# A change to a kernel

A Trainium2 kernel in raw Bass. Each change is traced through the code before it is run; then its result is given, and at the end why.

## The inputs

From the reference program:

~~~python
D_MODEL = 1024
BATCH = 1
SEQ = 512
DEPTH = 1
ROPE_THETA = 500000.0
NORM_EPS = 1e-6
BLOCK_Q = 128
MLA_HEADS = 8
MLA_NOPE_DIM = 64
MLA_ROPE_DIM = 32
MLA_QK_DIM = MLA_NOPE_DIM + MLA_ROPE_DIM
MLA_V_DIM = 64
MLA_Q_RANK = 384
MLA_KV_RANK = 256
MLA_WIDTH = MLA_HEADS * MLA_V_DIM
DIFF_HEADS = 4
DIFF_HEAD_DIM = 64
DIFF_V_DIM = 2 * DIFF_HEAD_DIM
DIFF_ROT_DIM = DIFF_HEAD_DIM // 4
DIFF_QK_WIDTH = DIFF_HEADS * 2 * DIFF_HEAD_DIM
DIFF_WIDTH = DIFF_HEADS * DIFF_V_DIM
N_BRANCHES = 2
IN_SIZES = (MLA_Q_RANK, MLA_KV_RANK, MLA_ROPE_DIM, DIFF_QK_WIDTH, DIFF_QK_WIDTH, DIFF_WIDTH, N_BRANCHES * D_MODEL)
IN_WIDTH = MLA_Q_RANK + MLA_KV_RANK + MLA_ROPE_DIM + 2 * DIFF_QK_WIDTH + DIFF_WIDTH + N_BRANCHES * D_MODEL
FFN_HIDDEN = ((-(-8 * D_MODEL // 3) + 255) // 256) * 256
CHUNK = 64
EPS = 1e-6
ATT_HEADS = 16
ATT_KV_HEADS = 2
HEAD_DIM = 64
ATT_GROUP = ATT_HEADS // ATT_KV_HEADS
ATT_WIDTH = ATT_HEADS * HEAD_DIM
KV_WIDTH = ATT_KV_HEADS * HEAD_DIM
def setup_inputs(seed=0):
    out = dict(first_inputs(seed))
    for name, value in second_inputs(seed + 1).items():
        if name != "x":
            out[name + "_2"] = value
    return out
def setup_inputs(seed=0):
    import zlib
    import numpy as np
    out = dict(_drawn_inputs(seed))
    spreads = {}
    factors = {'norm_mix_g': 3.063,
     'b_gate': 3.195,
     'mla_q_norm_g': 8.0,
     'mla_kv_norm_g': 8.0,
     'diff_lambda_k1': 8.0,
     'diff_lambda_q2': 8.0,
     'diff_subln_g': 6.647,
     'norm_ffn_g': 3.972,
     'norm_final_g': 2.842,
     'norm_g_2': 3.021,
     'b_merge_2': 24.562,
     'att_sinks_2': 64.0,
     'sg_b_2': 2.905,
     'sg_ln_g_2': 8.0,
     'sg_ln_b_2': 29.666}
    for name, (base, spread) in spreads.items():
        noise = np.random.default_rng([zlib.crc32(name.encode()), seed]).standard_normal(out[name].shape)
        drawn = base * np.exp(spread * noise) if base else spread * noise
        out[name] = __import__('jax').numpy.asarray(drawn.astype(out[name].dtype))
    for name, factor in factors.items():
        out[name] = (out[name] * factor).astype(out[name].dtype)
    return out
~~~

## The kernel

This version passes the check below. Parts that the changes do not touch are left out, as marked.

~~~python
import math
from contextlib import ExitStack
import concourse.bass as bass
from concourse import mybir
ALU = mybir.AluOpType
ACT = mybir.ActivationFunctionType
AX = mybir.AxisListType
F32 = mybir.dt.float32
F32R = mybir.dt.float32r
I32 = mybir.dt.int32
P = 128
S = 512
TT = S // P
D = 1024
KD = D // P
UNIT = 2048
EPS = 1e-6
NEG = -1e30
MH, MN, MR, MV = 8, 64, 32, 64
MQ = MN + MR
QR, KVR = 384, 256
LAT = QR + KVR + MR
DH, DD, DV = 4, 64, 128
FF = 2816
KF = FF // P
LAMBDA_INIT = 0.8 - 0.6 * math.exp(0.0)
AH, AG, AD = 16, 2, 64
CHUNK = 64
ROWS = [("norm_mix_g", 8), ("b_gate", 16), ("mla_q_norm_g", 3), ("mla_kv_norm_g", 2), ("diff_subln_g", 1),
# ... lines 30 to 33 left out
NROWS = sum(c for _, c in ROWS)
COUNTS = [("lat", 3), ("dv", 2), ("qn", 2), ("qp", 1), ("kn", 2), ("mv", 1), ("dk", 2), ("dq", 2),
# ... lines 36 to 43 left out
NU = _u
DOWN_K = (2, 4, 4, 4, 4, 4)
WIDE = {"lat": 2, "mv": 1, "dv": 2, "out": 2, "down": 6, "vs": 2, "wo": 2}
GROUP, PLACE, FULL = [], [], {}
_g = _first = 0
for _n, _c in COUNTS:
    for _i in range(_c):
        _per = 0 if (_n, _i) == ("lat", 2) else WIDE.get(_n, 0)
        _at = _i % _per if _per else 0
        GROUP.append(_g)
# ... lines 54 to 61 left out
def group_of(u):
    return GROUP[u]
def window_head(i, e):
    return 4 * (i // 2) + i % 2 + 2 * e
ACT_FREED = ([group_of(U0[n]) + i for n in ("dk", "dq") for i in range(2)]
# ... lines 67 to 69 left out
             + [group_of(U0[n]) + i for n in ("za", "ga", "gs") for i in range(4)])
LAG = 3
class Stream:
    def __init__(self, first, per, weights):
        self.first, self.per = first, per
        total, begins = sum(per), [sum(per[:i]) for i in range(len(per))]
        self.cuts = [total * sum(weights[:p]) // sum(weights) for p in range(len(weights) + 1)]
        def step_of(n):
            return next(p for p in range(len(weights)) if self.cuts[p + 1] > n)
        self.begins = begins
        self.banks = {}
        self.starts = {}
        for i, (n0, n) in enumerate(zip(begins, per)):
            self.starts.setdefault(step_of(n0), []).append(first + i)
            for m in range(2):
                self.banks.setdefault(step_of(n0 + (m + 1) * n // 2 - 1) + 1, []).append((first + i, m))
    def started(self, p):
        return self.starts.get(p, ())
    def pieces(self, p):
        a, b = self.cuts[p], self.cuts[p + 1]
        return [(self.first + i, max(a, n0) - n0, min(b, n0 + n) - n0)
                for i, (n0, n) in enumerate(zip(self.begins, self.per)) if a < b and n0 < b and a < n0 + n]
MLA_STEPS = 4 * MH + LAG
MLA_STREAM = Stream(U0["dk"], [48] * 4, [0, 0, 1] + [2] * (MLA_STEPS - 3))
DIFF_STEPS = 4 * DH + LAG + 4
DIFF_STREAM = Stream(U0["gate_m"] + 1, [24, 48, 24, 48, 24, 48, 24, 48],
                     [2] * 4 * DH + [4] * LAG + [5, 5, 5, 0])
WIN_PIECES = 32
WIN_STEPS = WIN_PIECES + LAG + 2
WIN_STREAM = Stream(U0["zs"], [48] * 4, [1] * WIN_STEPS)
def act_freed(g, m):
    return 2 * sum(a < g for a in ACT_FREED) + m + 1
def dve_freed(g, m):
    return 2 * (g - sum(a < g for a in ACT_FREED)) + m + 1
def scaled_when(t, n, by_dve, by_act):
    d, a = 3 * (n - 1), 2 * (n - 1)
    return (((by_dve, d + 1),), ((by_act, a + 1),), ((by_dve, d + 2),), ((by_dve, d + 3), (by_act, a + 2)))[t]
def freed(u, m):
    return dve_freed(group_of(u) + m // 2, m % 2)
def first_full(g):
    return FULL[g, 0][1]
def build(nc, A):
    with ExitStack() as ctx:
        def sem(name):
            return ctx.enter_context(nc.semaphore(name))
        def sems(names):
            return [sem(n) for n in names.split()]
        def keep(name, shape, dt=F32):
            return ctx.enter_context(nc.sbuf_tensor(name, shape, dt))
        def overlay(*tensors):
            with ExitStack() as sub:
                return [sub.enter_context(nc.sbuf_tensor(n, s, d)) for n, s, d in tensors]
# ... lines 122 to 140 left out
        (x_in, x_sc, rows, lamv, pos_i, pos_i2, pos_f, rt) = overlay(
            ("x_in", [P, TT, D], F32), ("x_sc", [P, TT, D], F32), ("rows", [P, P], F32), ("lamv", [P, 4, DD], F32),
            ("pos_i", [P, S], I32), ("pos_i2", [P, S], I32), ("pos_f", [P, 2, S], F32), ("rt", [P, 4, S], F32))
        (qm, km, vm, dk, dv, om_hi, om_lo, prob, qd) = overlay(
            ("qm", [P, MH, S], F32), ("km", [P, MH, S], F32), ("vm", [P, TT, MH * MV], F32), ("dk", [P, DH, S], F32),
            ("dv", [P, TT, S], F32), ("om_hi", [P, 4, S], F32R), ("om_lo", [P, 4, S], F32R), ("prob", [P, 4, S], F32),
            ("qd", [P, 2 * DH, S], F32R))
        (kd_hi, kd_lo, gates, _, od) = overlay(
            ("kd_hi", [P, 2 * DH, S], F32R), ("kd_lo", [P, 2 * DH, S], F32R), ("gates", [P, 8, S], F32),
            ("pad_od", [P, 16, S], F32), ("od", [P, DH, 2, S], F32R))
        (gates_b,) = overlay(("gates_b", [P, 8, S], F32))
# ... lines 152 to 157 left out
        with ExitStack() as b2:
            def b2keep(name, shape, dt=F32):
                return b2.enter_context(nc.sbuf_tensor(name, shape, dt))
            def b2share(*tensors):
                with ExitStack() as sub:
                    return [sub.enter_context(nc.sbuf_tensor(n, s, d)) for n, s, d in tensors]
# ... lines 164 to 177 left out
        ps_mm = ctx.enter_context(nc.psum_tensor("ps_mm", [P, 4, S], F32))
        ps_s = ctx.enter_context(nc.psum_tensor("ps_s", [P, 2, S], F32))
        ps_t = ctx.enter_context(nc.psum_tensor("ps_t", [P, S], F32))
        ps_o = ctx.enter_context(nc.psum_tensor("ps_o", [P, S], F32))
        def side_bank(k):
            return (ps_s[:, 0, :], ps_s[:, 1, :], ps_t[:, :], ps_o[:, :])[k % 4]
        at = [0]
        def cut(n):
            at[0] += n
            assert at[0] <= 384
            return small[:, at[0] - n:at[0]]
# ... lines 189 to 215 left out
        nope_kept, qp_roped, q_spread = sems("nope_kept qp_roped q_spread")
        d_swapped, d_roped, qd_hi_made, qd_lo_made, kd_hi_made, kd_lo_made = sems(
            "d_swapped d_roped qd_hi_made qd_lo_made kd_hi_made kd_lo_made")
        (s_full, max_made, exp_made, p_ready, t_full, pt_made, pv_done, o_hi_made, o_free) = sems(
            "s_full max_made exp_made p_ready t_full pt_made pv_done o_hi_made o_free")
        (diff_s_full, diff_max_made, diff_exp_made, diff_p_ready, diff_t_full, diff_pt_made, diff_pv_done,
         diff_rinv_made) = sems(
# ... lines 223 to 238 left out
        def chunks(ap):
            return ap.rearrange("a (k p) n -> p (a k) n", p=P)
# ... lines 241 to 246 left out
        C_DQ, C_DK, C_DV = LAT, LAT + 512, LAT + 1024
        C_G = LAT + 1536
        C2 = {"q2": 0, "kv2": 1024, "za": 1280, "u2": 2304, "vs": 3328, "zs": 4352, "ga": 5376, "gs": 6400}
        def unit_source(u):
# ... lines 251 to 254 left out
            def wide(m, c, at, ks=(4, 4)):
                k0 = sum(ks[:at])
                return m[:, k0:k0 + ks[at], c:c + 512], ks[at], 512
# ... lines 258 to 282 left out
            if name in ("dq", "dk"):
                b = {"dq": C_DQ, "dk": C_DK}[name]
                return w_in[:, :, b + c0:b + c0 + w], 8, w
            if name == "mrg_d":
# ... lines 287 to 291 left out
        def slot(t, s, k, w):
            return t[:, s, 0:k * w].rearrange("p (k n) -> p k n", k=k)
        block = ctx.enter_context(nc.Block())
        @block.sync
        def _(sp):
            def load(u, s, src, k, w):
                dst = slot(stage, s, k, w)
                if len(src.shape) == 4:
                    dst = dst.rearrange("p k (h e) -> p k h e", h=src.shape[2])
                    for kk in range(k):
                        sp.dma_start(dst[:, kk], src[:, kk]).then_inc(w_landed[s], 16)
                else:
                    sp.dma_start(dst, src).then_inc(w_landed[s], 16)
            def straight(u):
                if u >= 2:
                    sp.wait_ge(w_lo_made, u - 1)
                load(u, u % 2, *unit_source(u))
# ... lines 309 to 317 left out
            for i, name in enumerate(("diff_lambda_q1", "diff_lambda_k1", "diff_lambda_q2", "diff_lambda_k2")):
                sp.dma_start(lamv[:, i, :], A[name].broadcast_to([P, DD])).then_inc(lam_landed, 16)
            sp.dma_start(sinkb, A["att_sinks_2"].broadcast_to([P, AH])).then_inc(sink_landed, 16)
            for u in range(1, U0["out"]):
# ... lines 322 to 362 left out
        def landed_count(u):
            def dmas(v):
                return 3 if U0["qn"] <= v < U0["kn"] else 2 if U0["kn"] <= v < U0["dk"] else 1
            return 16 * sum(dmas(v) for v in range(u % 2, u + 1, 2))
        @block.gpsimd
        def _(pool):
# ... lines 369 to 384 left out
            G = nc.gpsimd
            linked = [4]
            def linked_after(ins):
                linked[0] += 1
                ins.then_inc(pool_chain, 1)
                pool.wait_ge(pool_chain, linked[0])
            for n in range(2 * DH):
                dst = dk[:, n, :] if n < DH else dq[:, n % 2, :]
                t = tmp[:, n % 2, :]
                pool.wait_ge(d_swapped, n + 1)
# ... lines 395 to 416 left out
        def _(act):
            def hi(u):
                s = u % 2
                src, k, w = unit_source(u)
                act.wait_ge(w_landed[s], landed_count(u))
                if u >= 2:
                    act.wait_ge(w_used, u - 1)
                nc.scalar.activation(w_hi[:, s, 0:k * w], stage[:, s, 0:k * w], ACT.Copy).then_inc(w_hi_made, 1)
            def bank(u, b):
                g, m = group_of(u) + b // 2, b % 2
                by, count = FULL[g, m]
                if by == "first":
                    act.wait_ge(first_bank_full, count)
                else:
                    act.wait_ge(w_used, count)
                return ps_mm[:, 2 * (g % 2) + m, :]
            def hi_half(u, h):
                s = u % 2
                src, k, w = unit_source(u)
                act.wait_ge(w_landed[s], landed_count(u))
                if u >= 2:
                    act.wait_ge(w_used, u - 1)
                n = k * w // 2
                ins = nc.scalar.activation(w_hi[:, s, h * n:(h + 1) * n], stage[:, s, h * n:(h + 1) * n], ACT.Copy)
                if h:
                    ins.then_inc(w_hi_made, 1)
            def squares(src, out, acc, signal):
                nc.scalar.activation(out, src, ACT.Square, accum_out=acc).then_inc(signal, 1)
            def norm_hi_chunk(row, base, k):
                act.wait_ge(norm_turned, base + k + 1)
                nc.scalar.activation(act_hi[:, k, :], side_bank(k), ACT.Copy,
                                     scale=col[:, ROW0[row] + k:ROW0[row] + k + 1]).then_inc(norm_hi, 1)
            def norm_hi_chunks(row, base):
                for k in range(KD):
                    norm_hi_chunk(row, base, k)
            def gate_bank(u, m, c):
                nc.scalar.activation((gates, gates_b)[c // 8][:, c % 8, :], bank(u, m), ACT.Tanh, scale=0.5,
                                     bias=hcol[:, ROW0["b_gate"] + c:ROW0["b_gate"] + c + 1]).then_inc(bank_free_act, 1)
            def diff_bank(u, m):
                n = 2 * (u - U0["dk"]) + m
                if n < DH:
                    nc.scalar.activation(dk[:, n, :], bank(u, m), ACT.Copy).then_inc(bank_free_act, 1)
                else:
                    if n >= DH + 2:
                        act.wait_ge(qd_lo_made, 2 * (n - DH - 1))
                    nc.scalar.activation(dq[:, n % 2, :], bank(u, m), ACT.Copy, scale=DD ** -0.5
                                         ).then_inc(bank_free_act, 1)
            def diff_q_hi(hd):
                act.wait_ge(d_roped, DH + hd + 1)
                for e in range(2):
                    rr = slice(e * DD, e * DD + DD)
                    nc.scalar.activation(qd[rr, 2 * hd + e, :], dq[rr, hd % 2, :], ACT.Copy).then_inc(qd_hi_made, 1)
            def diff_k_hi(hd):
                act.wait_ge(d_roped, hd + 1)
                act.wait_ge(s_full, 4 * MH)
                for e in range(2):
                    for half in range(2):
                        nc.scalar.activation(kd_hi[half * DD:half * DD + DD, 2 * hd + e, :], dk[e * DD:e * DD + DD, hd, :],
                                             ACT.Copy).then_inc(kd_hi_made, 1)
            def scale_tiles(out, src, c0=0, signal=norm_scaled_act):
                for t, n in ((1, D), (3, D // 2)):
                    nc.scalar.activation(out[:, t, 0:n], src[:, t, 0:n], ACT.Copy, scale=rstd[:, c0 + t:c0 + t + 1]
                                         ).then_inc(signal, 1)
            def half_scale(m, made, out, src, signal):
                act.wait_ge(rstd_made, made)
                t, n = ((1, D), (3, D // 2))[m]
                nc.scalar.activation(out[:, t, 0:n], src[:, t, 0:n], ACT.Copy, scale=rstd[:, t:t + 1]
                                     ).then_inc(signal, 1)
            def part_squares(i, t, kind, src, out, signal):
                c = 8 * kind + 4 * i + t
                squares(src[:, t, 512 * i:512 * i + 512], out, part[:, c:c + 1], signal)
            for t in range(TT):
                act.wait_ge(x_landed[t], 16)
                squares(x_in[:, t, :], x_sc[:, t, :], ssq[:, t:t + 1], norm_squared)
            act.wait_ge(rstd_made, 1)
            scale_tiles(x_sc, x_in)
            act.wait_ge(cols_made, 1)
            act.wait_ge(w_landed[0], landed_count(0))
            for k in range(KD):
                if k < 4:
                    cc = slice(512 * k, 512 * k + 512)
                    ins = nc.scalar.activation(w_hi[:, 0, cc], stage[:, 0, cc], ACT.Copy)
                if k == 3:
                    ins.then_inc(w_hi_made, 1)
# ... lines 501 to 517 left out
                act.wait_ge(lat_squared, 2 * t + 2)
            hi(5)
            for i in range(5):
                row = ROW0["mla_q_norm_g"] + i
                act.wait_ge(lat_turned, i + 1)
                nc.scalar.activation(lt_hi[:, i, :], side_bank(i), ACT.Copy, scale=col[:, row:row + 1]
                                     ).then_inc(lat_hi, 1)
            def spread_q(h):
                if h % 4 == 0:
                    act.wait_ge(qp_roped, h // 4 + 1)
                nc.scalar.activation(qm[MN:MQ, h, :], prob[32 * (h % 4):32 * (h % 4) + 32, 2 + h // 4, :],
                                     ACT.Copy).then_inc(q_spread, 1)
            for u in range(U0["qn"] + 1, U0["dk"] + 1):
                hi(u)
                v = u - 1
                if v < U0["qp"] or U0["kn"] <= v < U0["mv"]:
                    dst, i, scale = (qm, v - U0["qn"], MQ ** -0.5) if v < U0["qp"] else (km, v - U0["kn"], 1.0)
                    for m in range(2):
                        nc.scalar.activation(dst[0:MN, 4 * i + 2 * m + 1, :], bank(v, m)[MN:P, :],
                                             ACT.Copy, scale=scale).then_inc(nope_kept, 1)
                if v == U0["kn"] + 1 or v == U0["mv"]:
                    for h in range(2 * (v - U0["kn"]) - 2, 2 * (v - U0["kn"])):
                        spread_q(h)
            NP = 4 * MH
            for p in range(MLA_STEPS + DH):
                if p > LAG and (p - LAG - 1) % 4 == 3 and p - LAG - 1 < NP:
                    h = (p - LAG - 1) // 4
                    rr = slice((h % 2) * MV, (h % 2) * MV + MV)
                    act.wait_ge(pv_done, p - LAG)
                    nc.scalar.activation(om_hi[rr, h // 2, :], ps_o[rr, :], ACT.Copy).then_inc(o_hi_made, 1)
                if LAG <= p < NP + LAG:
                    q = p - LAG
                    n = P * (q % 4 + 1)
                    act.wait_ge(t_full, q + 1)
                    if q >= 2:
                        act.wait_ge(pv_done, q - 1)
                    nc.scalar.activation(pt[:, q % 2, 0:n], ps_t[:, 0:n], ACT.Copy).then_inc(pt_made, 1)
                if p < NP:
                    n = P * (p % 4 + 1)
                    act.wait_ge(max_made, p + 1)
                    if p in (2, 3):
                        act.wait_ge(q_spread, 4 * (p - 1))
                    if p >= 4:
                        act.wait_ge(t_full, p - 3)
                    nc.scalar.activation(prob[:, p % 4, 0:n], ps_s[:, p % 2, 0:n], ACT.Exp,
                                         bias=nmax[:, p % 4:p % 4 + 1],
                                         accum_out=rsum[:, p % 4:p % 4 + 1]).then_inc(exp_made, 1)
                if p < 2:
                    spread_q(4 + 2 * p)
                    spread_q(5 + 2 * p)
                for u, m in MLA_STREAM.banks.get(p, ()):
                    diff_bank(u, m)
                for u, m in MLA_STREAM.banks.get(p - 2, ()):
                    if u >= U0["dq"]:
                        diff_q_hi(2 * (u - U0["dq"]) + m)
                if NP + LAG <= p < NP + LAG + DH:
                    diff_k_hi(p - NP - LAG)
                for h in range(2):
                    for u in MLA_STREAM.started(p - 1 - h):
                        hi_half(u + 1, h)
                if p == MLA_STEPS + 1:
                    hi(U0["gate_m"] + 1)
            for m in range(2):
                gate_bank(U0["gate_m"], m, m)
            NP = 4 * DH
            for p in range(DIFF_STEPS + 1):
                hd, r = (p - LAG - 4) // 4, (p - LAG - 4) % 4
                if 0 <= hd < DH and r == 0:
                    act.wait_ge(diff_pv_done, 4 * hd + 4)
                    act.wait_ge(diff_rinv_made, hd + 1)
                    if hd:
                        act.wait_ge(o_turned, hd)
                    for t in range(TT):
                        c = 4 * (hd % 2) + t
                        nc.scalar.activation(o_sb[:, t * P:(t + 1) * P], ps_o[:, t * P:(t + 1) * P], ACT.Copy,
                                             scale=diff_rinv[:, c:c + 1]).then_inc(o_copied, 1)
                if 0 <= hd < DH and r == 3:
                    act.wait_ge(o_turned, hd + 1)
                    nc.scalar.activation(od[:, hd, 0, :], ps_t[:, :], ACT.Copy,
                                         scale=col[:, ROW0["diff_subln_g"]:ROW0["diff_subln_g"] + 1]
                                         ).then_inc(od_hi_made, 1)
                if LAG <= p < NP + LAG:
# ... lines 600 to 602 left out
                    if q >= 2:
                        act.wait_ge(diff_pv_done, q - 1)
                    nc.scalar.activation(pt[:, q % 2, 0:n], ps_t[:, 0:n], ACT.Copy).then_inc(diff_pt_made, 1)
                if p < NP:
                    n = P * (p % 4 + 1)
# ... lines 608 to 617 left out
                if 0 <= hd < DH and r == 0:
                    for t in range(TT):
                        act.wait_ge(o_copied, 4 * hd + t + 1)
                        squares(o_sb[:, t * P:(t + 1) * P], o_sq[:, t * P:(t + 1) * P], diff_ssq[:, t:t + 1], o_squared)
                for u, m in DIFF_STREAM.banks.get(p, ()):
                    i = u - U0["gate_m"]
                    if u >= U0["gate_b"]:
                        gate_bank(u, m, 8 + m)
                    elif i % 2 == 0:
                        if i == 4 and m == 0:
                            act.wait_ge(kd_lo_made, 4 * DH)
                        gate_bank(u, m, i + m)
                for u in DIFF_STREAM.started(p):
# ... lines 631 to 635 left out
            for c in range(-1, 8):
                if c % 2 and c < 7:
                    hi(U0["mrg_d"] + (c + 1) // 2 + 1)
                if c >= 0:
                    act.wait_ge(merged, c + 1)
                    nc.scalar.activation(act_hi[:, c, :], gates[:, c, :], ACT.Copy, scale=0.5).then_inc(merged_hi, 1)
            def hi_at(u, s, count, k, w):
                act.wait_ge(w_landed[s], count)
                act.wait_ge(w_used, u - 1)
                nc.scalar.activation(w_hi[:, s, 0:k * w], stage[:, s, 0:k * w], ACT.Copy).then_inc(w_hi_made, 1)
            uf = U0["ffn"]
            gf = group_of(uf)
# ... lines 648 to 661 left out
            with act.Fori(0, KF // 2) as j:
# ... lines 663 to 674 left out
                for m in range(2):
                    act.wait_ge(bank_free, j * 2 + freed(uf + 1, m))
                    nc.scalar.activation(h_hi[:, bass.ds(j * 2 + m, 1), :], sl[:, m:m + 1, :], ACT.Copy
                                         ).then_inc(h_hi_made, 1)
            ud = U0["down"]
# ... lines 680 to 695 left out
            for i in range(4):
                for m in range(2):
# ... lines 698 to 701 left out
                    for e in range(2):
                        rr = slice(e * AD, e * AD + AD)
                        nc.scalar.activation(q_split[rr, 2 * n + e, :], prob2[rr, m, :], ACT.Copy
                                             ).then_inc(q2_hi_made, 1)
            def z_bank(u, m):
                if u > U0["zs"]:
                    act.wait_ge(bank_free, freed(u - 1, m))
                nc.scalar.activation(tmp[:, m, :], bank(u, m), ACT.Tanh, scale=0.5
                                     ).then_inc(z_tanh, 1)
            act.wait_ge(k_roped, 1)
            for g in range(AG):
                for e in range(2):
                    nc.scalar.activation(k_hi[e * AD:e * AD + AD, g, :], kv[g * AD:g * AD + AD, 1, :], ACT.Copy
                                         ).then_inc(k_hi_made, 1)
            for i in range(4):
# ... lines 717 to 720 left out
            NP = WIN_PIECES
            for p in range(WIN_STEPS + 1):
                if LAG <= p < NP + LAG:
# ... lines 724 to 727 left out
                    if q // 8:
                        nc.scalar.activation(pt2[:, q % 2, :], ps_t[:, :], ACT.Copy).then_inc(win_pt_made, 1)
                    else:
                        nc.scalar.activation(pt2[:, q % 2, :].rearrange("p (e n) -> p e n", e=2)[:, :, P:2 * P],
                                             ps_t[:, :].rearrange("p (e n) -> p e n", e=2)[:, :, P:2 * P], ACT.Copy
                                             ).then_inc(win_pt_made, 1)
                if p < NP:
# ... lines 735 to 745 left out
                if p >= 1 and (p - 1) % 4 == 3 and p - 1 < NP:
                    act.wait_ge(sink_diff, (p - 1) // 4 + 1)
                    nc.scalar.activation(esink, dsink, ACT.Exp).then_inc(sink_exp, 1)
                for u, m in WIN_STREAM.banks.get(p, ()):
                    z_bank(u, m)
                for h in range(2):
                    for u in WIN_STREAM.started(p - 1 - h):
                        hi_half(u + 1, h)
            for i in range(4):
# ... lines 755 to 762 left out
                for c in (2 * i, 2 * i + 1):
                    nc.scalar.activation(at_hi[:, c, :], gz[:, c, :], ACT.Copy).then_inc(at_hi_made, 1)
            for i in range(4):
                u = U0["vs"] + i
# ... lines 767 to 777 left out
            def sig_bank(u, m, dst, c, row):
                nc.scalar.activation(dst[:, c, :], bank(u, m), ACT.Sigmoid,
                                     bias=col[:, row:row + 1]).then_inc(bank_free_act, 1)
# ... lines 781 to 789 left out
            for g in range(8):
# ... lines 791 to 793 left out
                act.wait_ge(mix_gated, g + 1)
                nc.scalar.activation(at_hi[:, g, :], tmp[:, g % 2, :], ACT.Copy).then_inc(sg_hi_made, 1)
                sig_bank(u, m, gu, g, ROW0["b_merge_2"] + 8 + g)
            for i in range(4):
                u = U0["sgo"] + i
                hi(u + 1)
                for m in range(2):
                    c = 2 * i + m
                    act.wait_ge(y_sum, c + 1)
                    nc.scalar.activation(act_hi[:, c, :], gu[:, c, :], ACT.Copy).then_inc(y_hi_made, 1)
            for i in range(4):
                u = U0["wo"] + i
# ... lines 806 to 815 left out
        def _(dve):
            V = nc.vector
            chain = [0]
            def link(ins):
                chain[0] += 1
                ins.then_inc(dve_chain, 1)
                return chain[0]
            def after(n):
                dve.wait_ge(dve_chain, n)
            def lo(u):
                s = u % 2
                src, k, w = unit_source(u)
                dve.wait_ge(w_hi_made, u + 1)
                V.tensor_tensor(w_lo[:, s, 0:k * w], stage[:, s, 0:k * w], w_hi[:, s, 0:k * w].bitcast(F32),
                                ALU.subtract).then_inc(w_lo_made, 1)
            def lo_half(u, h):
                s = u % 2
                src, k, w = unit_source(u)
                dve.wait_ge(w_hi_made, u + 1)
                n = k * w // 2
                ins = V.tensor_tensor(w_lo[:, s, h * n:(h + 1) * n], stage[:, s, h * n:(h + 1) * n],
                                      w_hi[:, s, h * n:(h + 1) * n].bitcast(F32), ALU.subtract)
                if h:
                    ins.then_inc(w_lo_made, 1)
            def bank(u, b):
                g, m = group_of(u) + b // 2, b % 2
                by, count = FULL[g, m]
                if by == "first":
                    dve.wait_ge(first_bank_full, count)
                else:
                    dve.wait_ge(w_used, count)
                return ps_mm[:, 2 * (g % 2) + m, :]
# ... lines 848 to 860 left out
            def rsqrt(n, scale, made=None, c0=0):
                after(link(V.tensor_scalar(var[:, c0:c0 + n], ssq[:, c0:c0 + n], scale, EPS, ALU.mult, ALU.add)))
                rsqrt_of(n, made, c0)
            def add_parts(kinds=1):
                after(link(V.tensor_reduce(ssq[:, 0:4 * kinds],
                                           part[:, 0:8 * kinds].rearrange("p (c i t) -> p c t i", c=kinds, i=2),
                                           AX.X, ALU.add)))
            def half_norm(m, signal, due, made, out, src, scaled):
                dve.wait_ge(signal, due)
                after(link(V.tensor_reduce(ssq[:, 2 * m:2 * m + 2],
                                           part[:, 0:8].rearrange("p (i t) -> p t i", i=2)[:, 2 * m:2 * m + 2, :],
                                           AX.X, ALU.add)))
                rsqrt(2, 1.0 / D, made, 2 * m)
                for t, n in (((0, 0),), ((2, 0), (3, D // 2)))[m]:
                    V.tensor_scalar(out[:, t, n:D], src[:, t, n:D], rstd[:, t:t + 1], None, ALU.mult
                                    ).then_inc(scaled, 1)
            def norm_lo_chunk(row, base, k):
                dve.wait_ge(norm_hi, base + k + 1)
                V.scalar_tensor_tensor(out=act_lo[:, k, :], in0=side_bank(k),
                                       scalar=col[:, ROW0[row] + k:ROW0[row] + k + 1],
                                       in1=act_hi[:, k, :].bitcast(F32), op0=ALU.mult, op1=ALU.subtract
                                       ).then_inc(norm_lo, 1)
            def norm_lo_chunks(row, base):
                for k in range(KD):
                    norm_lo_chunk(row, base, k)
            def token_rows(ap, w):
                return ap[:, 0:2 * w].rearrange("p (t n) -> p t n", t=2)
# ... lines 888 to 898 left out
            def scale_tiles(out, src, c0=0, signal=norm_scaled):
                for t, n in ((0, 0), (2, 0), (3, D // 2)):
                    V.tensor_scalar(out[:, t, n:D], src[:, t, n:D], rstd[:, c0 + t:c0 + t + 1], None, ALU.mult
                                    ).then_inc(signal, 1)
# ... lines 903 to 905 left out
            for k in range(KD):
                dve.wait_ge(norm_hi, k + 1)
                if k < 4:
                    cc = slice(512 * k, 512 * k + 512)
                    ins = V.tensor_tensor(w_lo[:, 0, cc], stage[:, 0, cc], w_hi[:, 0, cc].bitcast(F32), ALU.subtract)
                if k == 3:
                    ins.then_inc(w_lo_made, 1)
# ... lines 913 to 918 left out
            def angles(n, table_row, pos):
# ... lines 920 to 929 left out
                after(link(V.tensor_scalar(kk, ang, 1.0 / two_pi, magic, ALU.mult, ALU.add)))
                after(link(V.tensor_scalar(kk, kk, magic, None, ALU.subtract)))
                prev = ang
                for c in (c1, c2, c3, c4):
                    after(link(V.scalar_tensor_tensor(out=r, in0=kk, scalar=-c, in1=prev, op0=ALU.mult, op1=ALU.add)))
                    prev = r
                after(link(V.tensor_scalar(r, r, 3.1415925, -3.1415925, ALU.min, ALU.max)))
                V.scalar_tensor_tensor(out=ar, in0=r, scalar=-1.0, in1=r, op0=ALU.mult, op1=ALU.max
                                       ).then_inc(angle_ready, 1)
            dve.wait_ge(pos_landed, 16)
# ... lines 940 to 942 left out
            def keep_latents(u):
                if u == 1:
                    for t in range(TT):
                        V.tensor_copy(lat[:, t, 0:512], bank(u, t)).then_inc(bank_free, 1)
                else:
                    for m in range(2):
                        V.tensor_copy(lat[:, 2 * m:2 * m + 2, 512:LAT], token_rows(bank(u, m), LAT - 512)
                                      ).then_inc(bank_free, 1)
            lo(2)
            dve.wait_ge(lam_exp, 1)
            after(link(V.tensor_tensor(neglam, lexp[:, 1:2], lexp[:, 0:1], ALU.subtract)))
            link(V.tensor_scalar(neglam, neglam, LAMBDA_INIT, None, ALU.subtract))
            angles(1, 1, pos_f[:, 0, :])
            keep_latents(1)
# ... lines 957 to 971 left out
            for i in range(5):
                row = ROW0["mla_q_norm_g"] + i
                dve.wait_ge(lat_hi, i + 1)
                V.scalar_tensor_tensor(out=lt_lo[:, i, :], in0=side_bank(i), scalar=col[:, row:row + 1],
                                       in1=lt_hi[:, i, :].bitcast(F32), op0=ALU.mult, op1=ALU.subtract
                                       ).then_inc(lat_lo, 1)
            swap16 = [i ^ 16 for i in range(32)]
            swap8 = [i ^ 8 if i < 16 else i for i in range(32)]
            dve.wait_ge(lat_turned, 6)
            rr = slice(MN, MQ)
            src = side_bank(5)[MN:MQ, :]
            t = tmp[rr, 1, :]
            after(link(V.stream_shuffle(t, src, swap16)))
            after(link(V.tensor_tensor(t, t, rope_m[rr, 1, :], ALU.mult)))
            after(link(V.tensor_tensor(tmp[rr, 0, :], src, rope_m[rr, 0, :], ALU.mult)))
            after(link(V.tensor_tensor(tmp[rr, 0, :], tmp[rr, 0, :], t, ALU.add)))
            for h in range(MH):
                V.tensor_copy(km[MN:MQ, h, :], tmp[rr, 0, :]).then_inc(kpe_spread, 1)
            dve.wait_ge(sincos_made, 3)
            for t in range(TT):
                V.tensor_copy(dv[:, t, :], bank(U0["dv"] + 1, t)).then_inc(bank_free, 1)
            dve.wait_ge(kpe_spread, MH)
            def rope_bank(u, m, dst, tab, swap, scale=1.0, signal=None, count=None):
                src = bank(u, m)
# ... lines 996 to 1011 left out
                for m in range(2):
                    if u == U0["qp"]:
                        rope_bank(u, m, prob[:, 2 + m, :], rope_m, swap16, MQ ** -0.5, qp_roped, m + 1)
                        if m == 0:
                            lo(u + 2)
                        continue
                    src = bank(u, m)
                    if u < U0["qp"]:
                        i = u - U0["qn"]
                        dve.wait_ge(nope_kept, 2 * i + m + 1)
                        V.tensor_scalar(qm[0:MN, 4 * i + 2 * m, :], src[0:MN, :], MQ ** -0.5, None, ALU.mult
                                        ).then_inc(bank_free, 1)
                    else:
                        i = u - U0["kn"]
                        dve.wait_ge(nope_kept, 4 + 2 * i + m + 1)
                        V.tensor_copy(km[0:MN, 4 * i + 2 * m, :], src[0:MN, :]).then_inc(bank_free, 1)
            for t in range(TT):
                V.tensor_copy(vm[:, t, :], bank(U0["mv"], t)).then_inc(bank_free, 1)
            def diff_q_lo(hd):
                for e in range(2):
                    rr, other = slice(e * DD, e * DD + DD), slice((1 - e) * DD, (1 - e) * DD + DD)
                    dve.wait_ge(qd_hi_made, 2 * hd + e + 1)
                    V.tensor_tensor(qd[other, 2 * hd + e, :], dq[rr, hd % 2, :], qd[rr, 2 * hd + e, :].bitcast(F32),
                                    ALU.subtract).then_inc(qd_lo_made, 1)
            def diff_k_lo(hd):
                for e in range(2):
                    rr = slice(e * DD, e * DD + DD)
                    for half in range(2):
                        dve.wait_ge(kd_hi_made, 4 * hd + 2 * e + 2)
                        V.tensor_tensor(kd_lo[half * DD:half * DD + DD, 2 * hd + e, :], dk[rr, hd, :],
                                        kd_hi[rr, 2 * hd + e, :].bitcast(F32), ALU.subtract).then_inc(kd_lo_made, 1)
            NP = 4 * MH
            for p in range(MLA_STEPS + DH):
                if p < NP:
                    n = P * (p % 4 + 1)
                    b = p % 4
                    dve.wait_ge(s_full, p + 1)
                    if p >= 4:
                        dve.wait_ge(exp_made, p - 3)
                    V.tensor_reduce(nmax[:, b:b + 1], ps_s[:, p % 2, 0:n], AX.X, ALU.max, negate=True
                                    ).then_inc(max_made, 1)
                if p > LAG and (p - LAG - 1) % 4 == 3 and p - LAG - 1 < NP:
                    h = (p - LAG - 1) // 4
                    rr = slice((h % 2) * MV, (h % 2) * MV + MV)
                    dve.wait_ge(o_hi_made, h + 1)
                    V.tensor_tensor(om_lo[rr, h // 2, :], ps_o[rr, :], om_hi[rr, h // 2, :].bitcast(F32), ALU.subtract
                                    ).then_inc(o_free, 1)
                if 1 <= p <= NP:
                    q = p - 1
                    n = P * (q % 4 + 1)
                    b = q % 4
                    dve.wait_ge(exp_made, q + 1)
                    after(link(V.reciprocal(rinv[:, b:b + 1], rsum[:, b:b + 1])))
                    V.tensor_scalar(prob[:, b, 0:n], prob[:, b, 0:n], rinv[:, b:b + 1], None, ALU.mult
                                    ).then_inc(p_ready, 1)
                if p < 2:
                    lo_half(U0["dk"], p)
                for u, m in MLA_STREAM.banks.get(p, ()):
                    n = 2 * (u - U0["dk"]) + m
                    dve.wait_ge(bank_free_act, act_freed(group_of(u), m))
                    if n >= 2:
                        dve.wait_ge(d_roped, n - 1)
                    V.stream_shuffle(tmp[:, n % 2, :], dk[:, n, :] if n < DH else dq[:, n % 2, :], swap8
                                     ).then_inc(d_swapped, 1)
                for u, m in MLA_STREAM.banks.get(p - 2, ()):
                    if u >= U0["dq"]:
                        diff_q_lo(2 * (u - U0["dq"]) + m)
                if NP + LAG <= p < NP + LAG + DH:
                    diff_k_lo(p - NP - LAG)
                for h in range(2):
                    for u in MLA_STREAM.started(p - 3 - h):
                        lo_half(u + 1, h)
                if p == MLA_STEPS + 1:
                    lo(U0["gate_m"] + 1)
            def gated(u, m, c, gate_unit):
                dve.wait_ge(bank_free_act, act_freed(group_of(gate_unit), m))
                g = (gates, gates_b)[c // 8][:, c % 8, :]
                V.scalar_tensor_tensor(out=g, in0=g, scalar=1.0, in1=bank(u, m),
                                       op0=ALU.add, op1=ALU.mult).then_inc(bank_free, 1)
            NP = 4 * DH
            for p in range(DIFF_STEPS + 1):
                hd, r = (p - LAG - 4) // 4, (p - LAG - 4) % 4
                if 0 <= hd < DH and r == 3:
                    dve.wait_ge(od_hi_made, hd + 1)
                    V.scalar_tensor_tensor(out=od[:, hd, 1, :], in0=ps_t[:, :],
                                           scalar=col[:, ROW0["diff_subln_g"]:ROW0["diff_subln_g"] + 1],
                                           in1=od[:, hd, 0, :].bitcast(F32), op0=ALU.mult, op1=ALU.subtract
                                           ).then_inc(od_made, 1)
                if p < NP:
                    n = P * (p % 4 + 1)
                    for e in range(2):
                        b = 2 * (p % 4) + e
                        dve.wait_ge(diff_s_full, 2 * p + e + 1)
                        if p >= 4:
                            dve.wait_ge(diff_exp_made, 2 * (p - 4) + e + 1)
                        V.tensor_reduce(nmax[:, b:b + 1], ps_s[:, e, 0:n], AX.X, ALU.max, negate=True
                                        ).then_inc(diff_max_made, 1)
                if 1 <= p <= NP:
# ... lines 1110 to 1122 left out
                if 0 <= hd < DH and r == 2:
                    dve.wait_ge(diff_rstd_made, hd + 1)
                    for t in range(TT):
                        V.tensor_scalar(o_sb[:, t * P:t * P + P], o_sb[:, t * P:t * P + P], diff_rstd[:, t:t + 1], None,
                                        ALU.mult).then_inc(o_scaled, 1)
                for u, m in DIFF_STREAM.banks.get(p, ()):
                    i = u - U0["gate_m"]
                    if u < U0["gate_b"] and i % 2:
# ... lines 1131 to 1135 left out
            for c in range(-1, 8):
                if c >= 0:
# ... lines 1138 to 1142 left out
                    V.scalar_tensor_tensor(out=act_lo[:, c, :], in0=gates[:, c, :], scalar=0.5,
                                           in1=act_hi[:, c, :].bitcast(F32), op0=ALU.mult, op1=ALU.subtract
                                           ).then_inc(merged_lo, 1)
                if c % 2 and c < 7:
                    lo(U0["mrg_d"] + (c + 1) // 2 + 1)
            def add_residual(t, ps, n0):
                r = res[:, t, n0:n0 + 512]
                return V.tensor_tensor(r, ps, r, ALU.add)
            def lo_at(u, s, k, w):
                dve.wait_ge(w_hi_made, u + 1)
                V.tensor_tensor(w_lo[:, s, 0:k * w], stage[:, s, 0:k * w], w_hi[:, s, 0:k * w].bitcast(F32),
                                ALU.subtract).then_inc(w_lo_made, 1)
            uf = U0["ffn"]
            gf = group_of(uf)
# ... lines 1157 to 1168 left out
            with dve.Fori(0, KF // 2) as j:
                lo_at(j * 2 + (uf + 1), (uf + 1) % 2, 8, 256)
                lo_at(j * 2 + (uf + 2), uf % 2, 8, 256)
                for m in range(2):
# ... lines 1173 to 1180 left out
                    V.tensor_tensor(h_lo[:, bass.ds(j * 2 + m, 1), :], sl[:, m:m + 1, :],
                                    h_hi[:, bass.ds(j * 2 + m, 1), :].bitcast(F32), ALU.subtract
                                    ).then_inc(h_lo_made, 1)
            ud = U0["down"]
            dve.wait_ge(gf_landed, 16)
            for i in range(1, 13):
                lo(ud + i)
                for t in range(TT if i % 6 == 0 else 0):
                    n = i // 6 - 1
                    cc = slice(512 * n, 512 * n + 512)
                    add_residual(t, bank(ud + i - 1, t), 512 * n).then_inc(bank_free, 1)
                    dve.wait_ge(bank_free, freed(ud + i - 1, t))
# ... lines 1193 to 1202 left out
            def q_rests(n):
                for e in range(2):
                    rr, other = slice(e * AD, e * AD + AD), slice((1 - e) * AD, (1 - e) * AD + AD)
                    dve.wait_ge(q2_hi_made, 2 * n + e + 1)
                    V.tensor_tensor(q_split[other, 2 * n + e, :], prob2[rr, n % 2, :],
                                    q_split[rr, 2 * n + e, :].bitcast(F32), ALU.subtract).then_inc(q2_lo_made, 1)
            dve.wait_ge(norm_turned, 3 * KD)
            for i in range(4):
# ... lines 1211 to 1224 left out
            def z_bank(u, m, c, n):
                dve.wait_ge(z_tanh, n + 1)
                V.scalar_tensor_tensor(out=gu[:, c, :], in0=tmp[:, m, :], scalar=1.0, in1=bank(u, m), op0=ALU.add,
                                       op1=ALU.mult).then_inc(bank_free, 1)
            for i in range(4):
                u = U0["za"] + i
                lo(u + 1)
                if i == 0:
                    dve.wait_ge(v_turned, 1)
                    V.tensor_copy(v2[:, :, :], ps_t[:, :].rearrange("p (t n) -> p t n", t=TT)).then_inc(v2_made, 1)
                    for g in range(AG):
                        dve.wait_ge(k_hi_made, 2 * g + 2)
                        for e in range(2):
                            V.tensor_tensor(k_lo[e * AD:e * AD + AD, g, :], kv[g * AD:g * AD + AD, 1, :],
                                            k_hi[g * AD:g * AD + AD, g, :].bitcast(F32), ALU.subtract
                                            ).then_inc(k_lo_made, 1)
                V.scalar_tensor_tensor(out=res[:, i, :], in0=res[:, i, :], scalar=rstd[:, i:i + 1], in1=gf_b[:, :],
# ... lines 1242 to 1250 left out
            NP = WIN_PIECES
# ... lines 1252 to 1323 left out
            def layer_norm(t):
                c0 = link(V.tensor_scalar(vs[:, t, :], vs[:, t, :], mean[:, t:t + 1], rstd[:, t:t + 1], ALU.subtract,
                                          ALU.mult))
                after(c0)
                after(link(V.tensor_tensor(vs[:, t, :], vs[:, t, :], lng_b[:, :], ALU.mult)))
                V.tensor_tensor(vs[:, t, :], vs[:, t, :], lnb_b[:, :], ALU.add).then_inc(vs_normed, 1)
# ... lines 1330 to 1345 left out
            for g in range(8):
# ... lines 1347 to 1356 left out
                dve.wait_ge(sg_hi_made, g + 1)
                V.tensor_tensor(at_lo[:, g, :], tb, at_hi[:, g, :].bitcast(F32), ALU.subtract).then_inc(sg_lo_made, 1)
            for i in range(4):
                u = U0["sgo"] + i
# ... lines 1361 to 1385 left out
        def _(pe):
            T = nc.tensor
            PASSES = ((0, 0), (0, 1), (1, 0))
            def bank_due(g, m):
                if g >= 2:
                    if g - 2 in ACT_FREED:
                        pe.wait_ge(bank_free_act, act_freed(g - 2, m))
                    else:
                        pe.wait_ge(bank_free, dve_freed(g - 2, m))
# ... lines 1395 to 1459 left out
            def straight(u, kind, acts, a=0, b=None, chunk_waits=None, w_by_chunk=False):
                src, k, w = unit_source(u)
                g = group_of(u)
                unit(u, u % 2, g % 2, lambda m: bank_due(g, m), kind, k, w, acts, a, b,
                     chunk_waits=chunk_waits, w_by_chunk=w_by_chunk)
            def stream(st, p, acts):
                for u, a, b in st.pieces(p):
                    straight(u, "F", acts(u), a, b)
            def keep_warm(n):
                for _ in range(n):
                    T.matmul(ps_o[:, :], ident_r[:, :], window_r[:, :, :].rearrange("p e n -> p (e n)"),
                             start=True, stop=True)
# ... lines 1472 to 1516 left out
            pe.wait_ge(bank_free, freed(U0["mv"] - 1, 1))
            pe.wait_ge(kpe_spread, MH)
            NP = 4 * MH
            for p in range(MLA_STEPS):
                if p < NP:
# ... lines 1522 to 1529 left out
                    T.matmul(sb_[:, n - P:n], ident_r[:, :], causal_r[:, :], start=False, stop=True
                             ).then_inc(s_full, 1)
                q = p - LAG
                if q >= 0:
# ... lines 1534 to 1554 left out
            pe.wait_ge(bank_free, freed(U0["dv"] + 1, 3))
            pe.wait_ge(o_free, MH)
            om = (om_hi, om_lo)
            NP = 4 * DH
            for p in range(DIFF_STEPS):
                if p < NP:
                    h, t = p // 4, p % 4
                    n = P * (t + 1)
                    for e in range(2):
                        if p >= 1:
                            pe.wait_ge(diff_exp_made, 2 * (p - 1) + e + 1)
                        if t == 0 and e == 0:
                            pe.wait_ge(qd_lo_made, 2 * h + 2)
                            pe.wait_ge(kd_lo_made, 4 * h + 4)
                        for k in (kd_hi, kd_lo):
                            T.matmul(ps_s[:, e, 0:n], qd[:, 2 * h + e, t * P:(t + 1) * P], k[:, 2 * h + e, 0:n],
# ... lines 1571 to 1619 left out
                    def due(m):
                        if h == 0:
                            pe.wait_ge(bank_free_act, j * 2 + (act_freed(gf, m) - 2))
                        else:
                            pe.wait_ge(bank_free, j * 2 + (freed(uf + 1, m) - 2))
# ... lines 1625 to 1650 left out
            NP = WIN_PIECES
# ... lines 1652 to 1730 left out
_INS = ["x", "positions", "norm_mix_g", "w_in", "b_gate", "mla_q_norm_g", "mla_w_uq", "mla_kv_norm_g", "mla_w_ukv",
# ... lines 1732 to 1749 left out
def kernel(**inputs):
# ... lines 1751 to 1755 left out
    for name in _INS:
        a = np.ascontiguousarray(inputs[name])
        arrays[f"in_{name}"] = a
        aps[name] = nc.dram_tensor(f"in_{name}", a.shape, mybir.dt.from_np(a.dtype), kind="ExternalInput").ap()
    arrays["rope_freq"] = rope_frequencies()
    aps["rope_freq"] = nc.dram_tensor("rope_freq", (P, 2), F32, kind="ExternalInput").ap()
    aps["out"] = nc.dram_tensor("out", (1, S, D), F32, kind="ExternalOutput").ap()
# ... lines 1763 to 1766 left out
~~~

## The check

Each version is built for the chip and then run in the instruction-level simulator with its race detector on. The run must end, and the outputs must be finite and agree with the reference within bounds. A version can fail by a data race, a semaphore race, a deadlock, NaN or inf, wrong values, a read of memory that it has not written, or a refusal by the build. The simulator fills memory that was never written with NaN and refuses most reads of bytes that still belong to an earlier tile. The race detector takes semaphore waits and drains, with what follows from them, as order. Queue order serves between TensorE's matmuls and transposes, except in the row-tile case below; on another engine it does not order a compute instruction's write after an earlier compute instruction's read, whatever the distance. It also counts as data races, when nothing orders them, two engines on one PSUM bank and 32-partition quadrant, reads included; two matmuls from different row tiles of one tiling mode into one bank and quadrant; and two Pool instructions in which different Q7 cores both read or both write the same 16 partitions, the cores being counted from each operand's start partition. A wait on an engine's compute instruction covers its earlier compute instructions. Most reads of SBUF or PSUM bytes last written under another tensor's name are refused, padding included.

## Change 1, to the kernel above

~~~diff
--- before.py
+++ after.py
@@ -91,6 +91,10 @@
                 for i, (n0, n) in enumerate(zip(self.begins, self.per)) if a < b and n0 < b and a < n0 + n]
 MLA_STEPS = 4 * MH + LAG
 MLA_STREAM = Stream(U0["dk"], [48] * 4, [0, 0, 1] + [2] * (MLA_STEPS - 3))
+SPLIT_AT = {12 + i: [(0, i)] for i in range(4)}
+SPLIT_AT.update({18 + i: [(1, i)] for i in range(4)})
+SPLIT_AT.update({25 + i: [(2, i)] for i in range(4)})
+SPLIT_AT[MLA_STEPS] = [(3, i) for i in range(4)]
 DIFF_STEPS = 4 * DH + LAG + 4
 DIFF_STREAM = Stream(U0["gate_m"] + 1, [24, 48, 24, 48, 24, 48, 24, 48],
                      [2] * 4 * DH + [4] * LAG + [5, 5, 5, 0])
@@ -466,13 +470,12 @@
                 for e in range(2):
                     rr = slice(e * DD, e * DD + DD)
                     nc.scalar.activation(qd[rr, 2 * hd + e, :], dq[rr, hd % 2, :], ACT.Copy).then_inc(qd_hi_made, 1)
-            def diff_k_hi(hd):
+            def diff_k_hi(hd, piece):
+                e, half = piece // 2, piece % 2
                 act.wait_ge(d_roped, hd + 1)
-                act.wait_ge(s_full, 4 * MH)
-                for e in range(2):
-                    for half in range(2):
-                        nc.scalar.activation(kd_hi[half * DD:half * DD + DD, 2 * hd + e, :], dk[e * DD:e * DD + DD, hd, :],
-                                             ACT.Copy).then_inc(kd_hi_made, 1)
+                act.wait_ge(s_full, 8 * hd + 8)
+                nc.scalar.activation(kd_hi[half * DD:half * DD + DD, 2 * hd + e, :], dk[e * DD:e * DD + DD, hd, :],
+                                     ACT.Copy).then_inc(kd_hi_made, 1)
             def scale_tiles(out, src, c0=0, signal=norm_scaled_act):
                 for t, n in ((1, D), (3, D // 2)):
                     nc.scalar.activation(out[:, t, 0:n], src[:, t, 0:n], ACT.Copy, scale=rstd[:, c0 + t:c0 + t + 1]
@@ -539,7 +542,7 @@
                     for h in range(2 * (v - U0["kn"]) - 2, 2 * (v - U0["kn"])):
                         spread_q(h)
             NP = 4 * MH
-            for p in range(MLA_STEPS + DH):
+            for p in range(MLA_STEPS + 3):
                 if p > LAG and (p - LAG - 1) % 4 == 3 and p - LAG - 1 < NP:
                     h = (p - LAG - 1) // 4
                     rr = slice((h % 2) * MV, (h % 2) * MV + MV)
@@ -570,8 +573,8 @@
                 for u, m in MLA_STREAM.banks.get(p - 2, ()):
                     if u >= U0["dq"]:
                         diff_q_hi(2 * (u - U0["dq"]) + m)
-                if NP + LAG <= p < NP + LAG + DH:
-                    diff_k_hi(p - NP - LAG)
+                for hd, piece in SPLIT_AT.get(p, ()):
+                    diff_k_hi(hd, piece)
                 for h in range(2):
                     for u in MLA_STREAM.started(p - 1 - h):
                         hi_half(u + 1, h)
@@ -1033,15 +1036,14 @@
                     dve.wait_ge(qd_hi_made, 2 * hd + e + 1)
                     V.tensor_tensor(qd[other, 2 * hd + e, :], dq[rr, hd % 2, :], qd[rr, 2 * hd + e, :].bitcast(F32),
                                     ALU.subtract).then_inc(qd_lo_made, 1)
-            def diff_k_lo(hd):
-                for e in range(2):
-                    rr = slice(e * DD, e * DD + DD)
-                    for half in range(2):
-                        dve.wait_ge(kd_hi_made, 4 * hd + 2 * e + 2)
-                        V.tensor_tensor(kd_lo[half * DD:half * DD + DD, 2 * hd + e, :], dk[rr, hd, :],
-                                        kd_hi[rr, 2 * hd + e, :].bitcast(F32), ALU.subtract).then_inc(kd_lo_made, 1)
+            def diff_k_lo(hd, piece):
+                e, half = piece // 2, piece % 2
+                rr = slice(e * DD, e * DD + DD)
+                dve.wait_ge(kd_hi_made, 4 * hd + 2 * e + 1 + max(e, half))
+                V.tensor_tensor(kd_lo[half * DD:half * DD + DD, 2 * hd + e, :], dk[rr, hd, :],
+                                kd_hi[rr, 2 * hd + e, :].bitcast(F32), ALU.subtract).then_inc(kd_lo_made, 1)
             NP = 4 * MH
-            for p in range(MLA_STEPS + DH):
+            for p in range(MLA_STEPS + 3):
                 if p < NP:
                     n = P * (p % 4 + 1)
                     b = p % 4
@@ -1076,8 +1078,8 @@
                 for u, m in MLA_STREAM.banks.get(p - 2, ()):
                     if u >= U0["dq"]:
                         diff_q_lo(2 * (u - U0["dq"]) + m)
-                if NP + LAG <= p < NP + LAG + DH:
-                    diff_k_lo(p - NP - LAG)
+                for hd, piece in SPLIT_AT.get(p, ()):
+                    diff_k_lo(hd, piece)
                 for h in range(2):
                     for u in MLA_STREAM.started(p - 3 - h):
                         lo_half(u + 1, h)
~~~

### Trace

1. The hunks in order.
 - Constants: adds `SPLIT_AT`, a map from step to (hd, piece): hd 0 at steps 12–15, hd 1 at 18–21, hd 2 at 25–28, and all four pieces of hd 3 at `MLA_STEPS` = 35.
 - ACT `diff_k_hi(hd, piece)`: one copy per call from `dk` to `kd_hi`, waits on `d_roped` and `s_full` (now 8·hd + 8), increments `kd_hi_made`.
 - ACT loop range: `MLA_STEPS + DH` (39) becomes `MLA_STEPS + 3` (38).
 - ACT call site: pieces from `SPLIT_AT`.
 - DVE `diff_k_lo(hd, piece)`: one subtract into `kd_lo`, wait on `kd_hi_made` rewritten with `max(e, half)`, increments `kd_lo_made`.
 - DVE loop range 39 to 38.
 - DVE call site: pieces from `SPLIT_AT`.

2. Map. The three `update` and assignment ranges do not overlap, so no entry is overwritten. Each hd gets four pieces, 16 in all, which matches `pe.wait_ge(kd_lo_made, 4 * h + 4)` for h = 3 and `act.wait_ge(kd_lo_made, 4 * DH)`.

3. Memory under `kd_hi` and `kd_lo`. The `overlay` calls of `qm` and of `kd_hi` begin at the same place. `qm` takes 8·512·4 = 16 KiB at 0, `km` the next 16 KiB; `kd_hi` and `kd_lo` take the same two ranges in the same slot size. So slot 2·hd + e of `kd_hi` lies on head 2·hd + e of `qm`, and likewise `kd_lo` on `km`. Question: can a slot be overwritten while the MLA scores still need it? `s_full` rises once per step p, on the last score matmul, and head h covers steps 4h to 4h+3. Heads 2·hd and 2·hd + 1 are finished at count 4·(2·hd + 2) = 8·hd + 8, the new wait. For hd 0 that is 8, for hd 2 it is 24, for hd 3 it is 32. Later steps name only higher heads. The line `act.wait_ge(s_full, 8 * hd + 8)` closes this for ACT, and DVE inherits it through `kd_hi_made`. The score lines are partly left out (lines 1522–1529), but the printed step and head indexing supports this.

4. Source `dk`. Is head hd present at its steps? `MLA_STREAM` has cuts[p] = 192·(2p − 5)//65 from p = 3: 26 at p = 7, 50 at 11, 73 at 15, 97 at 19. The bank ends 23, 47, 71 and 95 fall in steps 6, 10, 14 and 18, so `banks` gives `dk` heads 0–3 at steps 7, 11, 15 and 19. Each is swapped by DVE in that step and then roped by Pool. `act.wait_ge(d_roped, hd + 1)` at steps 12, 18, 25 and 35 asks only for work started in earlier steps of ACT and DVE. No cycle arises from this wait.

5. Order of counts in `kd_hi_made`. ACT issues pieces 0..3 as (e, half) = (0,0), (0,1), (1,0), (1,1), so piece i of hd brings the count to 4·hd + i + 1. DVE reads `kd_hi[rr, 2 * hd + e, :]` with `rr` at e·DD, the half equal to e. For e = 0 that is piece 0; for e = 1 it is piece 3.
 The new wait `4 * hd + 2 * e + 1 + max(e, half)` gives, at hd 0:
 - piece 0: 0 + 0 + 1 + 0 = 1
 - piece 1: 0 + 0 + 1 + 1 = 2
 - piece 2 (e = 1, half = 0): 0 + 2 + 1 + 1 = 4
 - piece 3: 0 + 2 + 1 + 1 = 4
 As data order these suffice: e = 1 waits for piece 3, whose half it reads. No race on `kd_hi`.

6. The same waits against the step each is placed in. Piece 2 of hd 0 is `SPLIT_AT[14]` on both engines. DVE at step 14 therefore waits for `kd_hi_made` ≥ 4. Which ACT instruction supplies the fourth increment? Piece 3, in `SPLIT_AT[15]`, at ACT's step 15. Question: can ACT reach that point while DVE is held in step 14?
 ACT's step 15, before the `SPLIT_AT` loop, runs `if p < NP:` with NP = 32, and there `act.wait_ge(max_made, p + 1)`, that is `max_made` ≥ 16. `max_made` is incremented only by the DVE line `V.tensor_reduce(nmax[:, b:b + 1], ps_s[:, p % 2, 0:n], AX.X, ALU.max, negate=True).then_inc(max_made, 1)`, once per DVE step, at its top. After DVE's step 14 reduce the count is 15; the sixteenth comes from DVE's step 15.
 DVE's step 15 lies after its step 14 `diff_k_lo(0, 2)`, whose `dve.wait_ge(kd_hi_made, 4)` is in the same instruction stream. So DVE waits for ACT's piece 3, and ACT waits for DVE's reduce 16. Each engine has its own stream, and the Trainium skill describes VectorE and ScalarE queues as strict FIFO, so neither wait can be passed over.

7. Could another increment break the cycle? `kd_hi_made` is printed as incremented only in `diff_k_hi`; ACT has given 3 by the end of step 14 (pieces 0, 1, 2 at steps 12, 13, 14). The former version placed all four hi pieces of a head before ACT's end of one step, after the last `max_made` wait, so its wait of 4 was met without any later DVE work. The spread over steps removes that. Pool and PE cannot help: the two counts at issue come from ACT and DVE alone.

8. Do earlier steps get this far? At step 12, DVE waits for 1, which ACT gives in its own step 12, after `max_made` ≥ 13, which DVE has already given at the top of step 12. At step 13 the wait is 2, given in ACT's step 13. Both pass. Step 14 is the first that looks one ACT step ahead.

9. Remaining places. hd 1 piece 2 at step 20 and hd 2 piece 2 at step 27 have the same shape (waits 8 and 12, supplied at steps 21 and 28, both below NP). hd 3 has all four pieces in step 35, past NP, and would be served. The shortened range of 38 still contains step 36 for `hi(U0["gate_m"] + 1)` and `lo`, and step 37 for `banks.get(p - 2)` of the bank at 35. Operand partitions of the new single copies and subtracts are those of the former loops: starts 0 or 64, with both `kd_lo` inputs starting at the same e·64, so the two-input quadrant hazard does not arise.

10. Weighing. Steps 3–5 leave no unordered access before step 14, and the values written until then are the right ones. The circular wait at step 14 does not depend on timing: DVE needs ACT's step 15 piece, and ACT needs DVE's step 15 reduce. The forecast is a hang in the MLA loop, before any output is written.

Verdict before the run: it deadlocks (chance of passing: 3 in 100).

### Result

The version deadlocked.

~~~text
DeadlockException: Deadlock detected!
simulate(): machine quiescent with 11 timeline(s) still parked — deadlock:
  Core 0: DVE waits for ACT, ACT waits for DVE.
  The program has branches, so an instruction said to be still to come may never run.
  Core 0: DVE is stuck at I-2437 (TensorTensor, kernel.py:1043): kd_hi_made (Sem156) is 3 and must be >= 4. ACT I-744 (Activation, kernel.py:477) would add 1, but comes 4 instructions after I-738, where ACT is stuck; 12 more instructions would add to it.
  Core 0: ACT is stuck at I-738 (EventSemaphore, just before kernel.py:565): max_made (Sem159) is 15 and must be >= 16. DVE I-2442 (TensorReduce, kernel.py:1053) would add 1, but comes 3 instructions after I-2437, where DVE is stuck; 16 more instructions would add to it.
  Core 0: PL is stuck at I-335 (EventSemaphore, just before kernel.py:400): d_swapped (Sem152) is 2 and must be >= 3. DVE I-2451 (StreamShuffle, kernel.py:1076) would add 1, but comes 8 instructions after I-2437, where DVE is stuck; 5 more instructions would add to it.
  Core 0: PE is stuck at I-4772 (Matmult, kernel.py:1553): o_free (Sem166) is 2 and must be >= 3. DVE I-2444 (TensorTensor, kernel.py:1059) would add 1, but comes 4 instructions after I-2437, where DVE is stuck; 5 more instructions would add to it.
  Core 0: SP is stuck at I-109 (DMACopy, kernel.py:308): w_lo_made (Sem103) is 
~~~

## Why change 1 failed

Another version passed the same check. Against the failing version:

~~~diff
--- before.py
+++ after.py
@@ -471,7 +471,8 @@
                     rr = slice(e * DD, e * DD + DD)
                     nc.scalar.activation(qd[rr, 2 * hd + e, :], dq[rr, hd % 2, :], ACT.Copy).then_inc(qd_hi_made, 1)
             def diff_k_hi(hd, piece):
-                e, half = piece // 2, piece % 2
+                e = piece // 2
+                half = (piece % 2) ^ e
                 act.wait_ge(d_roped, hd + 1)
                 act.wait_ge(s_full, 8 * hd + 8)
                 nc.scalar.activation(kd_hi[half * DD:half * DD + DD, 2 * hd + e, :], dk[e * DD:e * DD + DD, hd, :],
@@ -1037,9 +1038,10 @@
                     V.tensor_tensor(qd[other, 2 * hd + e, :], dq[rr, hd % 2, :], qd[rr, 2 * hd + e, :].bitcast(F32),
                                     ALU.subtract).then_inc(qd_lo_made, 1)
             def diff_k_lo(hd, piece):
-                e, half = piece // 2, piece % 2
+                e = piece // 2
+                half = (piece % 2) ^ e
                 rr = slice(e * DD, e * DD + DD)
-                dve.wait_ge(kd_hi_made, 4 * hd + 2 * e + 1 + max(e, half))
+                dve.wait_ge(kd_hi_made, 4 * hd + 2 * e + 1)
                 V.tensor_tensor(kd_lo[half * DD:half * DD + DD, 2 * hd + e, :], dk[rr, hd, :],
                                 kd_hi[rr, 2 * hd + e, :].bitcast(F32), ALU.subtract).then_inc(kd_lo_made, 1)
             NP = 4 * MH
~~~

DVE stops in step 14 of the MLA loop. `SPLIT_AT[14]` holds piece 2 of hd 0, so e = 1 and half = 0, and `dve.wait_ge(kd_hi_made, 4 * hd + 2 * e + 1 + max(e, half))` asks for 0 + 2 + 1 + 1 = 4. ACT has made pieces 0, 1 and 2, so the count is 3. The fourth comes from piece 3, in ACT's step 15, behind `act.wait_ge(max_made, p + 1)`, which asks for 16. DVE raises `max_made` once per step and has made 15; its sixteenth reduce follows I-2437 in its own stream. The message prints this pair: I-2437 at 3 of 4, I-738 at 15 of 16. The parked Pool, PE and SP lines look like consequences.

The wait was needed for data: the subtract reads `kd_hi[rr, 2 * hd + e, :]` with `rr` at e·64, the half that the old order wrote last for e = 1. `half = (piece % 2) ^ e` in both functions makes piece 2 write that half, and the new wait of 4·hd + 2·e + 1 = 3 is met within ACT's step 14. That cures the fault, since the half read is still covered.

A chip would hang too: both waits are in the code, and the Trainium skill's tensor-engine page calls the ACT and DVE queues strict FIFO.

The trace in hindsight. The forecast was right. Step 6 decided it, and the message prints its four counts: `kd_hi_made` 3 against 4, `max_made` 15 against 16. Step 3 leans on left-out score lines, as it says. Step 9's same-shaped pairs, hd 1 at step 20 waiting for 8 and hd 2 at step 27 waiting for 12, were not run in the failing version; the repair changes their waits to 7 and 11. The pass of the other version settles, for the simulator, the doubts of steps 3 and 4 about early writes over `qm` and `km` and the `d_roped` waits, since those lines are unchanged there.

To carry over. When work done after a loop is spread over the steps of two engines that feed each other every step, check that each wait is met by a piece the other engine issues before its next wait on this one; a count that includes the next step's piece closes a cycle.
